# A change to a kernel

A Trainium2 kernel in Tile for eight cores. Each change is traced through the code before it is run; then its result is given, and at the end why.

## The inputs

From the reference program:

~~~python
D_MODEL = 1024
BATCH = 1
SEQ = 1024
DEPTH = 1
CHUNK = 64
D_MIX = D_MODEL
D_CONV = D_MIX // 2
CONV_GROUPS = 8
CONV_WIDTH = 31
HEAD_DIM = 64
N_HEADS = (D_MIX - D_CONV) // HEAD_DIM
N_KV = 2
GROUP = N_HEADS // N_KV
WINDOW = 128
WINDOW_CHUNKS = WINDOW // CHUNK
IN_COLS = 2 * D_CONV + N_HEADS * HEAD_DIM + 2 * N_KV * HEAD_DIM
N_EXPERTS = 32
TOP_K = 4
D_FF = D_MODEL
SWIGLU_LIMIT = 7.0
SWIGLU_ALPHA = 1.702
EXPERT_BLOCK = 128
EPS = 1e-5
kernel_name = "hybrid_conformer_swa_sink_moe_block"
_drawn_inputs = setup_float32
def setup_float32(seed: int = 0) -> dict:
    key = jax.random.key(0)
    ks = jax.random.split(key, 20)
    f32 = jnp.float32
    nrm = lambda k, shape, s: jax.random.normal(k, shape, f32) * s
    return {
        "x": nrm(ks[0], (BATCH, SEQ, D_MODEL), 1.0),
        "norm1_g": 1.0 + nrm(ks[1], (D_MODEL,), 0.02),
        "w_in": nrm(ks[2], (D_MODEL, IN_COLS), D_MODEL ** -0.5),
        "conv_w": nrm(ks[3], (CONV_WIDTH, D_CONV), CONV_WIDTH ** -0.5),
        "conv_b": nrm(ks[4], (D_CONV,), 0.02),
        "conv_ln_g": 1.0 + nrm(ks[5], (D_CONV,), 0.02),
        "conv_ln_b": nrm(ks[6], (D_CONV,), 0.02),
        "q_norm_g": 1.0 + nrm(ks[7], (HEAD_DIM,), 0.02),
        "k_norm_g": 1.0 + nrm(ks[8], (HEAD_DIM,), 0.02),
        "sinks": nrm(ks[9], (N_HEADS,), 1.0),
        "w_out": nrm(ks[10], (D_MIX, D_MODEL), D_MIX ** -0.5),
        "norm2_g": 1.0 + nrm(ks[11], (D_MODEL,), 0.02),
        "router_w": nrm(ks[12], (D_MODEL, N_EXPERTS), D_MODEL ** -0.5),
        "router_b": nrm(ks[13], (N_EXPERTS,), 0.01),
        "w1": nrm(ks[14], (N_EXPERTS, D_MODEL, 2 * D_FF), D_MODEL ** -0.5),
        "b1": nrm(ks[15], (N_EXPERTS, 2 * D_FF), 0.02),
        "w2": nrm(ks[16], (N_EXPERTS, D_FF, D_MODEL), D_FF ** -0.5),
        "b2": nrm(ks[17], (N_EXPERTS, D_MODEL), 0.02),
    }
def setup_float32(seed=0):
    import zlib
    import numpy as np
    out = dict(_drawn_inputs(seed))
    spreads = {}
    factors = {'q_norm_g': 6.055, 'k_norm_g': 3.577, 'sinks': 4.121, 'b1': 5.498, 'b2': 6.289}
    for name, (base, spread) in spreads.items():
        noise = np.random.default_rng([zlib.crc32(name.encode()), seed]).standard_normal(out[name].shape)
        drawn = base * np.exp(spread * noise) if base else spread * noise
        out[name] = __import__('jax').numpy.asarray(drawn.astype(out[name].dtype))
    for name, factor in factors.items():
        out[name] = (out[name] * factor).astype(out[name].dtype)
    return out
def setup_inputs():
    return {k: jnp.asarray(v).astype(jnp.bfloat16) for k, v in setup_float32(0).items()}
~~~

## The kernel

This version passes the check below.

~~~python
import numpy as np
import ml_dtypes
import concourse.bass as bass
from concourse import mybir
from concourse.kernels.custom_comms.mesh import (
    tile_mesh_allgather_device,
    tile_mesh_einops_device,
)
BF = mybir.dt.bfloat16
F32 = mybir.dt.float32
U32 = mybir.dt.uint32
AF = mybir.ActivationFunctionType
OP = mybir.AluOpType
AX = mybir.AxisListType
ALL = ("core_a", "core_b", "hbm")
GROUPS = [list(range(8))]
EPS = 1e-5
W = 32
NE = 4
def input_shard_spec():
    return {
        "w1": (ALL, None, None),
        "b1": (ALL, None),
        "w2": (ALL, None, None),
    }
def kernel(tc, ins, outs):
    nc = tc.nc
    out = outs[0]
    PS = bass.MemoryType.PSUM
    V, S, P, T, G = nc.vector, nc.scalar, nc.sync, nc.tensor, nc.gpsimd
    bfc = np.zeros((128, 128 + 128 + 32 + 128), np.float32)
    bfc[:, 0:128] = np.eye(128)
    bfc[:, 128:256] = np.triu(np.ones((128, 128)), 1)
    bfc[:, 256:288] = np.arange(32)[None, :]
    bfc[:, 288:416] = 1.0
    c_bf = nc.inline_tensor(bfc.astype(ml_dtypes.bfloat16), name="c_bf")
    fl = np.ones((8, 64, 1), np.float32)
    fl[0] = 0.0
    c_fl = nc.inline_tensor(fl, name="c_fl")
    mk = np.zeros((8, 128), np.float32)
    mk[0, 0:64] = -1e30
    c_mk = nc.inline_tensor(mk.astype(ml_dtypes.bfloat16), name="c_mk")
    pid = nc.sync.partition_id()
    from contextlib import ExitStack
    with ExitStack() as es:
        big = es.enter_context(tc.tile_pool(name="big", bufs=1))
        wk = es.enter_context(tc.tile_pool(name="wk", bufs=1))
        tmp = es.enter_context(tc.tile_pool(name="tmp", bufs=2))
        pa = es.enter_context(tc.tile_pool(name="pa", bufs=5, space=PS))
        pcp = es.enter_context(tc.tile_pool(name="pcp", bufs=1, space=PS))
        pt = es.enter_context(tc.tile_pool(name="pt", bufs=2, space=PS))
        def bank():
            return pa.tile([128, 512], F32, name="bank")
        def tbank():
            return pt.tile([128, 1024], BF, name="tbank")
        K48 = 49152
        R1 = K48 + 32768
        F = 2 * K48
        M = 3 * K48 + 32768
        xb = big.tile([128, 1024], BF, name="xb", offset=M)
        xa = big.tile([128, 1024], BF, name="xa", offset=F + 30720)
        P.dma_start(out=xb[:], in_=ins["x"][0, bass.ds(pid * 128, 128), :])
        hoff = (pid * 128 + 960) % 1024
        P.dma_start(out=xa[0:64, :], in_=ins["x"][0, bass.ds(hoff, 64), :])
        P.dma_start(out=xa[64:128, :], in_=ins["x"][0, bass.ds(pid * 128, 64), :])
        cb = wk.tile([128, 416], BF, name="cb")
        S.dma_start(out=cb[:], in_=c_bf[:])
        ident, tri, iota, ones = cb[:, 0:128], cb[:, 128:256], cb[:, 256:288], cb[:, 288:416]
        rowsA = wk.tile([82, 128], BF, name="rowsA")
        rowsB = wk.tile([124, 128], BF, name="rowsB")
        V.memset(rowsA[:], 0.0)
        S.dma_start(out=rowsB[:], in_=ins["conv_w"][:, :].flatten().rearrange("(r c) -> r c", c=128))
        S.dma_start(out=rowsA[0:8, :], in_=ins["norm1_g"][:].rearrange("(r c) -> r c", c=128))
        G.dma_start(out=rowsA[80:81, 0:64], in_=ins["q_norm_g"][:].rearrange("(r c) -> r c", r=1))
        G.dma_start(out=rowsA[81:82, 0:64], in_=ins["k_norm_g"][:].rearrange("(r c) -> r c", r=1))
        G.dma_start(out=rowsA[8:16, :], in_=ins["norm2_g"][:].rearrange("(r c) -> r c", c=128))
        G.dma_start(out=rowsA[16:80, :], in_=ins["b1"][:, :].flatten().rearrange("(r c) -> r c", c=128))
        w_qkv = big.tile([128, 8, 768], BF, name="w_qkv", offset=F)
        w_cv = big.tile([128, 8, 1024], BF, name="w_cv", offset=F + 12288)
        w_o = big.tile([128, 8, 1024], BF, name="w_o", offset=F + 32768)
        win = ins["w_in"].rearrange("(k p) f -> p k f", p=128)
        P.dma_start(out=w_qkv[:, 0:4, :], in_=win[:, 0:4, 1024:1792])
        P.dma_start(out=w_qkv[:, 4:8, :], in_=win[:, 4:8, 1024:1792])
        flag = wk.tile([64, 1], F32, name="flag")
        mrow = wk.tile([1, 128], BF, name="mrow")
        P.dma_start(out=flag[:], in_=c_fl[bass.ds(pid, 1), :, :].rearrange("o p f -> (o p) f"))
        P.dma_start(out=mrow[:], in_=c_mk[bass.ds(pid, 1), :])
        P.dma_start(out=w_cv[:, 0:4, :], in_=win[:, 0:4, 0:1024])
        P.dma_start(out=w_cv[:, 4:8, :], in_=win[:, 4:8, 0:1024])
        sinkr = wk.tile([128, 4], BF, name="sinkr")
        sk = ins["sinks"][:].rearrange("(a b) -> b a", b=2)
        with nc.allow_non_contiguous_dma(reason="tiny"):
            G.dma_start(out=sinkr[0:64, :], in_=sk[0:1, :].partition_broadcast(64))
            G.dma_start(out=sinkr[64:128, :], in_=sk[1:2, :].partition_broadcast(64))
        cvb = wk.tile([1, 512], BF, name="cvb")
        G.dma_start(out=cvb[:], in_=ins["conv_b"][:].rearrange("(r c) -> r c", r=1))
        lngb = big.tile([128, 2, 512], BF, name="lngb", offset=M + 14336)
        G.dma_start(out=lngb[:, 0, :], in_=ins["conv_ln_g"][:].rearrange("(r c) -> r c", r=1).partition_broadcast(128))
        G.dma_start(out=lngb[:, 1, :], in_=ins["conv_ln_b"][:].rearrange("(r c) -> r c", r=1).partition_broadcast(128))
        rwt = wk.tile([128, 8, 32], BF, name="rwt")
        G.dma_start(out=rwt[:], in_=ins["router_w"].rearrange("(k p) f -> p k f", p=128))
        rbt = wk.tile([128, 32], BF, name="rbt")
        G.dma_start(out=rbt[:], in_=ins["router_b"][:].rearrange("(r c) -> r c", r=1).partition_broadcast(128))
        b2t = big.tile([32, 1024], BF, name="b2t", offset=M + 16384)
        G.dma_start(out=b2t[:], in_=ins["b2"][:, :])
        P.dma_start(out=w_o[:], in_=ins["w_out"].rearrange("(k p) f -> p k f", p=128))
        w1t, w2t = [], []
        for e in range(NE):
            base = (e % 3) * K48
            a = big.tile([128, 8, 2048], BF, name=f"w1_{e}", offset=base)
            b = big.tile([128, 8, 1024], BF, name=f"w2_{e}", offset=base + 32768)
            w1t.append(a)
            w2t.append(b)
        def load_w1(e):
            src1 = ins["w1"][e].rearrange("(k p) f -> p k f", p=128)
            for k in range(8):
                P.dma_start(out=w1t[e][:, k, :], in_=src1[:, k, :])
        def load_w2(e):
            src2 = ins["w2"][e].rearrange("(k p) f -> p k f", p=128)
            for k in range(4):
                P.dma_start(out=w2t[e][:, 2 * k:2 * k + 2, :], in_=src2[:, 2 * k:2 * k + 2, :])
        load_w1(0)
        load_w2(0)
        load_w1(1)
        nhalf = wk.tile([128, 16], F32, name="nhalf")
        V.memset(nhalf[:], -0.5)
        onesf = wk.tile([128, 128], F32, name="onesf")
        V.memset(onesf[:], 1.0)
        identf = wk.tile([128, 128], F32, name="identf")
        V.tensor_copy(identf[:], ident)
        def mean_square(src, name):
            junk = big.tile([128, 1024], BF, name="junk", offset=F + 28672)
            ss = wk.tile([128, 1], F32, name="ss_" + name)
            S.activation(out=junk[:], in_=src, func=AF.Square, accum_out=ss[:])
            V.tensor_scalar(out=ss[:], in0=ss[:], scalar1=1.0 / 1024, scalar2=EPS, op0=OP.mult, op1=OP.add)
            r = wk.tile([128, 1], F32, name="r_" + name)
            G.tensor_tensor(out=r[:], in0=ss[:], in1=nhalf[:, 0:1], op=OP.pow)
            return ss, r
        vA = wk.tile([128, 82], F32, name="vA")
        vB = wk.tile([128, 124], BF, name="vB")
        tb = tbank()
        T.transpose(tb[:, 0:8], rowsA[0:8, :], ident[0:8, 0:8])
        g1m = wk.tile([128, 8], F32, name="g1m")
        V.tensor_scalar(out=g1m[:], in0=tb[:, 0:8], scalar1=-1.0, scalar2=None, op0=OP.add)
        uh = big.tile([128, 8, 192], BF, name="uh", offset=R1)
        ul = big.tile([128, 8, 192], BF, name="ul", offset=R1 + 3072)
        uc = big.tile([128, 8, 160], BF, name="uc", offset=R1 + 6144)
        tb = tbank()
        for k in range(8):
            T.transpose(tb[:, k * 128:(k + 1) * 128], xb[:, k * 128:(k + 1) * 128], ident)
        t3 = tb[:].rearrange("p (k c) -> p k c", k=8)
        S.activation(out=uh[:, :, 64:192], in_=t3, func=AF.Copy)
        V.tensor_tensor(out=ul[:, :, 64:192], in0=uh[:, :, 64:192], in1=g1m[:].unsqueeze(2).to_broadcast([128, 8, 128]), op=OP.mult)
        tb = tbank()
        for k in range(8):
            T.transpose(tb[:, k * 64:(k + 1) * 64], xa[0:64, k * 128:(k + 1) * 128], ident[0:64, 0:64])
        t3 = tb[:, 0:512].rearrange("p (k c) -> p k c", k=8)
        S.activation(out=uh[:, :, 0:64], in_=t3, func=AF.Copy)
        V.tensor_tensor(out=ul[:, :, 0:64], in0=uh[:, :, 0:64], in1=g1m[:].unsqueeze(2).to_broadcast([128, 8, 64]), op=OP.mult)
        V.tensor_tensor(out=uc[:], in0=uh[:, :, 32:192], in1=ul[:, :, 32:192], op=OP.add)
        msb, rb = mean_square(xb[:], "xb")
        msa, ra = mean_square(xa[:], "xa")
        psq, pskB, pskA = bank(), bank(), bank()
        for i, u in enumerate((uh, ul)):
            for k in range(8):
                f = dict(start=(i == 0 and k == 0), stop=(i == 1 and k == 7))
                T.matmul(pskB[:, 0:256], lhsT=u[:, k, 64:192], rhs=w_qkv[:, k, 512:768], **f)
                T.matmul(psq[:, 0:512], lhsT=u[:, k, 64:192], rhs=w_qkv[:, k, 0:512], **f)
                T.matmul(pskA[:, 0:256], lhsT=u[:, k, 0:128], rhs=w_qkv[:, k, 512:768], **f)
        ssq = wk.tile([128, 12], F32, name="ssq")
        sq = big.tile([128, 512], F32, name="sq", offset=M + 12288)
        sq2 = big.tile([128, 256], F32, name="sq2", offset=R1 + 15104)
        S.activation(out=sq2[:, 0:128], in_=pskA[:, 0:128], func=AF.Square)
        S.activation(out=sq2[:, 128:256], in_=pskB[:, 0:128], func=AF.Square)
        V.tensor_reduce(out=ssq[:, 8:12], in_=sq2[:].rearrange("p (h d) -> p h d", d=64), axis=AX.X, op=OP.add)
        S.activation(out=sq[:], in_=psq[:, 0:512], func=AF.Square)
        V.tensor_reduce(out=ssq[:, 0:8], in_=sq[:].rearrange("p (h d) -> p h d", d=64), axis=AX.X, op=OP.add)
        e2 = wk.tile([128, 2], F32, name="e2")
        V.tensor_scalar(out=e2[:, 0:1], in0=msa[:], scalar1=EPS, scalar2=None, op0=OP.mult)
        V.tensor_scalar(out=e2[:, 1:2], in0=msb[:], scalar1=EPS, scalar2=None, op0=OP.mult)
        rq = wk.tile([128, 12], F32, name="rq")
        V.tensor_scalar(out=ssq[:, 8:10], in0=ssq[:, 8:10], scalar1=1.0 / 64, scalar2=e2[:, 0:1], op0=OP.mult, op1=OP.add)
        V.tensor_scalar(out=ssq[:, 10:12], in0=ssq[:, 10:12], scalar1=1.0 / 64, scalar2=e2[:, 1:2], op0=OP.mult, op1=OP.add)
        V.tensor_scalar(out=ssq[:, 0:8], in0=ssq[:, 0:8], scalar1=1.0 / 64, scalar2=e2[:, 1:2], op0=OP.mult, op1=OP.add)
        G.tensor_tensor(out=rq[:, 8:12], in0=ssq[:, 8:12], in1=nhalf[:, 0:4], op=OP.pow)
        G.tensor_tensor(out=rq[:, 0:8], in0=ssq[:, 0:8], in1=nhalf[:, 0:8], op=OP.pow)
        qn = big.tile([128, 8, 64], F32, name="qn", offset=R1 + 9984)
        kn = big.tile([128, 2, 2, 64], F32, name="kn", offset=R1 + 12032)
        for i, ps in enumerate((pskA, pskB)):
            V.tensor_tensor(out=kn[:, i], in0=ps[:, 0:128].rearrange("p (h d) -> p h d", d=64),
                            in1=rq[:, 8 + 2 * i:10 + 2 * i].unsqueeze(2).to_broadcast([128, 2, 64]), op=OP.mult)
        V.tensor_tensor(out=qn[:], in0=psq[:, 0:512].rearrange("p (h d) -> p h d", d=64),
                        in1=rq[:, 0:8].unsqueeze(2).to_broadcast([128, 8, 64]), op=OP.mult)
        vv = []
        for i, (ps, r) in enumerate(((pskA, ra), (pskB, rb))):
            t = wk.tile([128, 2, 2, 64], BF, name=f"v{i}")
            S.activation(out=t[:], in_=ps[:, 128:256].rearrange("p (g d) -> p g d", g=2).unsqueeze(2).to_broadcast([128, 2, 2, 64]),
                         func=AF.Copy, scale=r[:])
            vv.append(t)
        tb = tbank()
        T.transpose(tb[:, 0:82], rowsA[:], ident[0:82, 0:82])
        T.transpose(tb[:, 128:252], rowsB[:], ident[0:124, 0:124])
        V.tensor_copy(vB[:], tb[:, 128:252])
        V.tensor_copy(vA[:], tb[:, 0:82])
        g2T = vA[:, 8:16]
        gqk = wk.tile([64, 1], F32, name="gqk")
        V.tensor_scalar(out=gqk[:], in0=vA[0:64, 80:81], scalar1=vA[0:64, 81:82], scalar2=0.125, op0=OP.mult, op1=OP.mult)
        sinkf = wk.tile([128, 4], F32, name="sinkf")
        V.tensor_copy(sinkf[:], sinkr[:])
        kT = big.tile([64, 2, 2, 128], F32, name="kT", offset=R1 + 4096)
        qT = big.tile([64, 2, 8, 64], F32, name="qT", offset=R1)
        tk = bank()
        for i in range(4):
            T.transpose(tk[0:64, i * 128:(i + 1) * 128], kn[:, i // 2, i % 2, :], identf[:])
        V.tensor_scalar(out=kT[:].rearrange("p a g c -> p (a g c)"), in0=tk[0:64, 0:512], scalar1=gqk[:], scalar2=None, op0=OP.mult)
        for hh in range(2):
            tq = bank()
            for h in range(4):
                T.transpose(tq[0:64, h * 128:(h + 1) * 128], qn[:, hh * 4 + h, :], identf[:])
            S.activation(out=qT[:, :, hh * 4:(hh + 1) * 4, :].rearrange("p c h t -> p h c t"),
                         in_=tq[0:64, :].rearrange("p (h c t) -> p h c t", h=4, c=2), func=AF.Copy)
        dgb = wk.tile([128, 128], F32, name="dgb")
        dga = wk.tile([64, 64], F32, name="dga")
        V.tensor_scalar(out=dgb[:], in0=identf[:], scalar1=rb[:], scalar2=0.5, op0=OP.mult, op1=OP.mult)
        V.tensor_scalar(out=dga[:], in0=identf[0:64, 0:64], scalar1=ra[0:64, :], scalar2=0.5, op0=OP.mult, op1=OP.mult)
        V.tensor_scalar(out=dga[:], in0=dga[:], scalar1=flag[:], scalar2=None, op0=OP.mult)
        pb = bank()
        T.matmul(pb[:, 32:160], lhsT=onesf[:], rhs=dgb[:], start=True, stop=True)
        T.matmul(pb[:, 0:32], lhsT=onesf[0:64, :], rhs=dga[:, 32:64], start=True, stop=True)
        rbh = wk.tile([128, 160], F32, name="rbh")
        S.activation(out=rbh[:], in_=pb[:, 0:160], func=AF.Copy)
        z = big.tile([128, 4, 160], BF, name="z", offset=R1 + 8704)
        for cp in range(2):
            pv, pg = bank(), bank()
            for part, ps in enumerate((pv, pg)):
                for c2 in range(2):
                    col = part * 512 + (cp * 2 + c2) * 128
                    for k in range(8):
                        T.matmul(ps[:, c2 * 160:(c2 + 1) * 160], lhsT=w_cv[:, k, col:col + 128], rhs=uc[:, k, :],
                                 start=(k == 0), stop=(k == 7))
            gs = big.tile([128, 2, 160], F32, name=f"gs{cp}", offset=F + 9216 + 1280 * cp)
            rb2 = rbh[:].unsqueeze(1).to_broadcast([128, 2, 160])
            V.tensor_tensor(out=gs[:], in0=pg[:, 0:320].rearrange("p (c t) -> p c t", c=2), in1=rb2, op=OP.mult)
            S.activation(out=gs[:], in_=gs[:], func=AF.Tanh)
            V.scalar_tensor_tensor(out=gs[:], in0=gs[:], scalar=1.0, in1=rb2, op0=OP.add, op1=OP.mult)
            V.tensor_tensor(out=z[:, cp * 2:cp * 2 + 2, :], in0=gs[:], in1=pv[:, 0:320].rearrange("p (c t) -> p c t", c=2), op=OP.mult)
        mx = wk.tile([128, 2, 4], F32, name="mx")
        nmx = wk.tile([128, 2, 4], F32, name="nmx")
        den = wk.tile([128, 2, 4], F32, name="den")
        esk = wk.tile([128, 2, 4], F32, name="esk")
        ex = big.tile([128, 2, 4, 128], BF, name="ex", offset=R1 + 13056)
        pn = big.tile([128, 2, 4, 128], BF, name="pn", offset=R1 + 6144)
        pT = big.tile([128, 2, 4, 128], BF, name="pT", offset=R1 + 9984)
        mixT = big.tile([128, 8, 128], BF, name="mixT", offset=M + 2048)
        scs = [bank(), bank()]
        for c in range(2):
            sc = scs[c]
            for hp in range(4):
                o = sc[:, hp * 128:(hp + 1) * 128]
                T.matmul(o, lhsT=qT[:, c, 2 * hp:2 * hp + 2, :], rhs=kT[:, c, hp // 2, :], start=True, stop=(c == 1))
                if c == 0:
                    T.matmul(o, lhsT=ones[0:1, :], rhs=mrow[:], start=False, stop=True)
            V.tensor_reduce(out=mx[:, c, :], in_=sc[:].rearrange("p (h c) -> p h c", h=4), axis=AX.X, op=OP.max)
            V.tensor_tensor(out=mx[:, c, :], in0=mx[:, c, :], in1=sinkf[:], op=OP.max)
            V.tensor_scalar(out=nmx[:, c, :], in0=mx[:, c, :], scalar1=-1.0, scalar2=None, op0=OP.mult)
            for hp in range(4):
                S.activation(out=ex[:, c, hp, :], in_=sc[:, hp * 128:(hp + 1) * 128], func=AF.Exp,
                             bias=nmx[:, c, hp:hp + 1], accum_out=den[:, c, hp:hp + 1])
            V.tensor_tensor(out=esk[:, c, :], in0=nmx[:, c, :], in1=sinkf[:], op=OP.add)
            S.activation(out=esk[:, c, :], in_=esk[:, c, :], func=AF.Exp)
            V.tensor_tensor(out=den[:, c, :], in0=den[:, c, :], in1=esk[:, c, :], op=OP.add)
            V.reciprocal(out=den[:, c, :], in_=den[:, c, :])
            V.tensor_tensor(out=pn[:, c], in0=ex[:, c], in1=den[:, c, :].unsqueeze(2).to_broadcast([128, 4, 128]), op=OP.mult)
            tb = tbank()
            for hp in range(4):
                T.transpose(tb[:, hp * 128:(hp + 1) * 128], pn[:, c, hp, :], ident)
            S.activation(out=pT[:, c].rearrange("p a b -> p (a b)"), in_=tb[:, 0:512], func=AF.Copy)
            ov = bank()
            for hp in range(4):
                T.matmul(ov[:, hp * 128:(hp + 1) * 128], lhsT=vv[c][:, hp // 2, :, :], rhs=pT[:, c, hp, :], start=True, stop=True)
            for h2 in range(2):
                V.tensor_copy(mixT[h2 * 64:(h2 + 1) * 64, 4:8, c * 64:(c + 1) * 64],
                              ov[h2 * 64:(h2 + 1) * 64, :].rearrange("p (h a t) -> p h a t", h=4, a=2)[:, :, h2, :])
        diag = big.tile([128, 4, 31, 128], BF, name="diag", offset=3 * K48)
        vB3 = vB[:].rearrange("p (t c) -> p c t", c=4)
        for ct in range(4):
            for t0 in range(0, 31, 4):
                tn = min(4, 31 - t0)
                eng = V if ct == 0 or (ct == 1 and t0 < 16) else G
                eng.tensor_tensor(
                    out=diag[:, ct, t0:t0 + tn, :],
                    in0=ident.unsqueeze(1).to_broadcast([128, tn, 128]),
                    in1=vB3[:, ct, t0:t0 + tn].unsqueeze(2).to_broadcast([128, tn, 128]),
                    op=OP.mult,
                )
        pc = pcp.tile([128, 512], F32, name="pc")
        T.matmul(pc[:], lhsT=ones[0:1, :], rhs=cvb[:], start=True, stop=False)
        for ct in range(4):
            for tap in range(31):
                T.matmul(pc[:, ct * 128:(ct + 1) * 128], lhsT=z[:, ct, 2 + tap:130 + tap], rhs=diag[:, ct, tap, :],
                         start=False, stop=(ct == 3 and tap == 30))
        st = wk.tile([128, 6], F32, name="st")
        V.bn_stats(out=st[:], in_=pc[:])
        mv = wk.tile([128, 2], F32, name="mv")
        V.bn_aggr(out=mv[:], in_=st[:])
        rl = wk.tile([128, 1], F32, name="rl")
        V.tensor_scalar(out=rl[:], in0=mv[:, 1:2], scalar1=EPS, scalar2=None, op0=OP.add)
        G.tensor_tensor(out=rl[:], in0=rl[:], in1=nhalf[:, 0:1], op=OP.pow)
        y1 = big.tile([128, 512], F32, name="y1", offset=F)
        th = big.tile([128, 512], F32, name="th", offset=F + 2048)
        zs = big.tile([128, 512], BF, name="zs", offset=F + 4096)
        V.scalar_tensor_tensor(out=y1[:], in0=pc[:], scalar=mv[:, 0:1], in1=lngb[:, 0, :], op0=OP.subtract, op1=OP.mult)
        V.scalar_tensor_tensor(out=y1[:], in0=y1[:], scalar=rl[:], in1=lngb[:, 1, :], op0=OP.mult, op1=OP.add)
        S.activation(out=th[:], in_=y1[:], func=AF.Tanh, scale=0.5)
        V.scalar_tensor_tensor(out=zs[:], in0=th[:], scalar=1.0, in1=y1[:], op0=OP.add, op1=OP.mult)
        tb = tbank()
        for ct in range(4):
            T.transpose(tb[:, ct * 128:(ct + 1) * 128], zs[:, ct * 128:(ct + 1) * 128], ident)
        S.activation(out=mixT[:, 0:4, :].rearrange("p a b -> p (a b)"), in_=tb[:, 0:512], func=AF.Copy, scale=0.5)
        load_w2(1)
        h = big.tile([128, 1024], F32, name="h", offset=M + 4096)
        ph = [bank(), bank()]
        for i, k in enumerate([4, 5, 6, 7, 0, 1, 2, 3]):
            for n in range(2):
                T.matmul(ph[n][:], lhsT=mixT[:, k, :], rhs=w_o[:, k, n * 512:(n + 1) * 512], start=(i == 0), stop=(i == 7))
        for n in range(2):
            V.tensor_tensor(out=h[:, n * 512:(n + 1) * 512], in0=ph[n][:], in1=xb[:, n * 512:(n + 1) * 512], op=OP.add)
        rwf = wk.tile([128, 8, 32], F32, name="rwf")
        V.tensor_tensor(out=rwf[:], in0=rwt[:], in1=g2T.unsqueeze(2).to_broadcast([128, 8, 32]), op=OP.mult)
        hT = big.tile([128, 8, 128], F32, name="hT", offset=F + 5120)
        for n in range(2):
            ps = bank()
            for k in range(4):
                T.transpose(ps[:, k * 128:(k + 1) * 128], h[:, (n * 4 + k) * 128:(n * 4 + k + 1) * 128], identf[:])
            dst = hT[:, n * 4:(n + 1) * 4, :].rearrange("p a b -> p (a b)")
            if n == 0:
                S.activation(out=dst, in_=ps[:], func=AF.Copy)
            else:
                V.tensor_copy(dst, ps[:])
        ms2, r2 = mean_square(h[:], "h")
        pl = bank()
        for k in range(8):
            T.matmul(pl[:, 0:32], lhsT=hT[:, k, :], rhs=rwf[:, k, :], start=(k == 0), stop=(k == 7))
        vn = big.tile([128, 1024], BF, name="vn", offset=M + 8192)
        lg = wk.tile([128, 32], F32, name="lg")
        V.scalar_tensor_tensor(out=lg[:], in0=pl[:, 0:32], scalar=r2[:], in1=rbt[:], op0=OP.mult, op1=OP.add)
        m8 = wk.tile([128, 8], F32, name="m8")
        V.max(out=m8[:], in_=lg[:])
        i8 = wk.tile([128, 8], U32, name="i8")
        V.max_index(out=i8[:], in_max=m8[:], in_values=lg[:])
        i8f = wk.tile([128, 8], F32, name="i8f")
        V.tensor_copy(i8f[:], i8[:])
        oh = wk.tile([128, 32, 4], F32, name="oh")
        V.tensor_tensor(out=oh[:], in0=iota.unsqueeze(2).to_broadcast([128, 32, 4]),
                        in1=i8f[:, 0:4].unsqueeze(1).to_broadcast([128, 32, 4]), op=OP.is_equal)
        msk = wk.tile([128, 32], F32, name="msk")
        V.tensor_reduce(out=msk[:], in_=oh[:], axis=AX.X, op=OP.add)
        mskb = wk.tile([128, 32], BF, name="mskb")
        V.tensor_copy(mskb[:], msk[:])
        pr = bank()
        T.matmul(pr[:, 0:32], lhsT=tri, rhs=mskb[:], start=True, stop=True)
        rk = wk.tile([128, 32], F32, name="rk")
        V.tensor_scalar(out=rk[:], in0=msk[:], scalar1=-1000.0, scalar2=1000.0, op0=OP.mult, op1=OP.add)
        V.tensor_tensor(out=rk[:], in0=rk[:], in1=pr[:, 0:32], op=OP.add)
        sel = big.tile([128, 32, W], BF, name="sel", offset=M + 10240)
        V.tensor_tensor(out=sel[:], in0=iota.unsqueeze(1).to_broadcast([128, 32, W]),
                        in1=rk[:].unsqueeze(2).to_broadcast([128, 32, W]), op=OP.is_equal)
        S.activation(out=vn[:], in_=h[:], func=AF.Copy, scale=r2[:])
        recvs = []
        for kh in range(2):
            send = big.tile([128, 8, 4, 128], BF, name=f"send{kh}", offset=3 * K48 + 8192 * kh)
            recv = big.tile([128, 8, 4, 128], BF, name=f"recv{kh}", offset=3 * K48 + 16384 + 8192 * kh)
            recvs.append(recv)
            for kk in range(4):
                k = kh * 4 + kk
                for n in range(2):
                    ps = bank()
                    T.matmul(ps[:], lhsT=vn[:, k * 128:(k + 1) * 128], rhs=sel[:, n * 16:(n + 1) * 16, :], start=True, stop=True)
                    dst = send[:, n * 4:(n + 1) * 4, kk, :]
                    src = ps[:].rearrange("p (s c) -> p s c", s=4)
                    if n == 0:
                        V.tensor_scalar(out=dst, in0=src, scalar1=g2T[:, k:k + 1], scalar2=None, op0=OP.mult)
                    else:
                        S.activation(out=dst, in_=src, func=AF.Copy, scale=g2T[:, k:k + 1])
            tile_mesh_einops_device(tc, recv[:].rearrange("p s k c -> p s (k c)"),
                                    send[:].rearrange("p s k c -> p (s k c)"),
                                    rearrange="R p (S c) -> S p R c", replica_groups=GROUPS)
        ge = wk.tile([128, 32], F32, name="ge")
        nm = wk.tile([128, 1], F32, name="nm")
        V.tensor_scalar(out=nm[:], in0=m8[:, 0:1], scalar1=-1.0, scalar2=None, op0=OP.mult)
        S.activation(out=ge[:], in_=lg[:], func=AF.Exp, bias=nm[:])
        load_w1(2)
        load_w2(2)
        gm = wk.tile([128, 32], F32, name="gm")
        gs = wk.tile([128, 1], F32, name="gsum")
        V.scalar_tensor_tensor(out=gm[:], in0=ge[:], scalar=1.0, in1=msk[:], op0=OP.mult, op1=OP.mult, accum_out=gs[:])
        V.reciprocal(out=gs[:], in_=gs[:])
        gt = wk.tile([128, 32], BF, name="gt")
        V.tensor_scalar(out=gt[:], in0=gm[:], scalar1=gs[:], scalar2=None, op0=OP.mult)
        cT = big.tile([128, 8, 8, 16], BF, name="cT", offset=M + 2048)
        sel4 = sel[:].rearrange("p (R e) (h r) -> p h e R r", e=4, h=2)
        gth3 = gt[:].rearrange("p (R e) -> p e R", e=4)
        for hh in range(2):
            V.tensor_tensor(out=cT[:, hh * 4:(hh + 1) * 4, :, :], in0=sel4[:, hh],
                            in1=gth3.unsqueeze(3).to_broadcast([128, 4, 8, 16]), op=OP.mult)
        cmb = big.tile([128, 8, 128], BF, name="cmb", offset=M)
        tb = tbank()
        for f in range(8):
            T.transpose(tb[:, f * 128:(f + 1) * 128], cT[:, f, :, :].rearrange("p a b -> p (a b)"), ident)
        V.tensor_copy(cmb[:].rearrange("p a b -> p (a b)"), tb[:])
        gT = wk.tile([32, 128], BF, name="gT")
        tb = tbank()
        T.transpose(tb[0:32, 0:128], gt[:], ident)
        V.tensor_copy(gT[:], tb[0:32, 0:128])
        b1l = wk.tile([128, 64], F32, name="b1l")
        V.tensor_scalar(out=b1l[:], in0=vA[:, 16:80], scalar1=1.0, scalar2=None, op0=OP.add)
        ysend = [big.tile([128, 8, 512], BF, name=f"ysend{n}", offset=3 * K48 + 8192 * n) for n in range(2)]
        for e in range(NE):
            act = big.tile([128, 8, 2, 8, 16], BF, name="act", offset=M + 12288)
            for j in range(8):
                ps = bank()
                for part in range(2):
                    col = part * 1024 + j * 128
                    for k in range(8):
                        T.matmul(ps[:, part * 256:(part + 1) * 256], lhsT=w1t[e][:, k, col:col + 128],
                                 rhs=recvs[k // 4][:, :, k % 4, e * 32:(e + 1) * 32], start=(k == 0), stop=(k == 7))
                bc = 16 + e * 16 + j
                xl = tmp.tile([128, 256], BF, name="xl")
                S.activation(out=xl[:], in_=ps[:, 256:512], func=AF.Identity, bias=b1l[:, e * 16 + 8 + j:e * 16 + 9 + j])
                xg = tmp.tile([128, 256], BF, name="xg")
                V.tensor_scalar(out=xg[:], in0=ps[:, 0:256], scalar1=vA[:, bc:bc + 1], scalar2=7.0, op0=OP.add, op1=OP.min)
                sg = tmp.tile([128, 256], BF, name="sg")
                S.activation(out=sg[:], in_=xg[:], func=AF.Sigmoid, scale=1.702)
                V.tensor_scalar(out=xl[:], in0=xl[:], scalar1=8.0, scalar2=-6.0, op0=OP.min, op1=OP.max)
                V.tensor_tensor(out=xl[:], in0=xl[:], in1=xg[:], op=OP.mult)
                V.tensor_tensor(out=act[:, j].rearrange("p h s r -> p s h r"), in0=sg[:].rearrange("p (s h r) -> p s h r", s=8, h=2),
                                in1=xl[:].rearrange("p (s h r) -> p s h r", s=8, h=2), op=OP.mult)
            if e == 0:
                load_w1(3)
                load_w2(3)
            for n in range(2):
                for hh in range(2):
                    ps = bank()
                    for j in range(8):
                        T.matmul(ps[:], lhsT=act[:, j, hh, :, :], rhs=w2t[e][:, j, n * 512:(n + 1) * 512],
                                 start=(j == 0), stop=(j == 7))
                    dst = ysend[n][:, hh * 4 + e, :]
                    if hh == 0:
                        V.tensor_copy(dst, ps[:])
                    else:
                        S.activation(out=dst, in_=ps[:], func=AF.Copy)
        outv = out[0].rearrange("(r p) f -> p r f", p=128)
        yr, ob, every = [], [], []
        for n in range(2):
            yr.append(big.tile([128, 8, 512], BF, name=f"yr{n}", offset=K48 + 8192 * n))
            tile_mesh_einops_device(tc, yr[n][:], ysend[n][:], rearrange="R (S r) f c -> S (R r) f c", replica_groups=GROUPS)
        for n in range(2):
            ob = big.tile([128, 512], BF, name=f"ob{n}", offset=3 * K48 + 16384 + 1024 * n)
            ps = bank()
            T.matmul(ps[:], lhsT=gT[:], rhs=b2t[:, n * 512:(n + 1) * 512], start=True, stop=False)
            for f in range(8):
                T.matmul(ps[:], lhsT=cmb[:, f, :], rhs=yr[n][:, f, :], start=False, stop=(f == 7))
            V.tensor_tensor(out=ob[:], in0=ps[:], in1=h[:, n * 512:(n + 1) * 512], op=OP.add)
            every = big.tile([128, 8, 512], BF, name=f"every{n}", offset=K48 + 16384 + 8192 * n)
            tile_mesh_allgather_device(tc, every[:], ob[:], "R p f -> S p R f", replica_groups=GROUPS)
            P.dma_start(out=outv[:, :, n * 512:(n + 1) * 512], in_=every[:])
~~~

## The check

Each version is built for the chip and then run in the instruction-level simulator with its race detector on. The run must end, and the outputs must be finite and agree with the reference within bounds. A version can fail by a data race, a semaphore race, a deadlock, NaN or inf, wrong values, a read of memory that it has not written, or a refusal by the build. The simulator fills memory that was never written with NaN and refuses most reads of bytes that still belong to an earlier tile. Tile gives a tile its slot at its first write; tiles of one tag take their slots in the order in which the code first writes them, while other ready work may be reordered; a deadlock over slots is found when the kernel is built.

## Change 1, to the kernel above

~~~diff
--- before.py
+++ after.py
@@ -9,6 +9,8 @@
 BF = mybir.dt.bfloat16
 F32 = mybir.dt.float32
 U32 = mybir.dt.uint32
+I32 = mybir.dt.int32
+ET = mybir.EngineType
 AF = mybir.ActivationFunctionType
 OP = mybir.AluOpType
 AX = mybir.AxisListType
@@ -41,6 +43,7 @@
     mk[0, 0:64] = -1e30
     c_mk = nc.inline_tensor(mk.astype(ml_dtypes.bfloat16), name="c_mk")
     pid = nc.sync.partition_id()
+    pidv = nc.vector.partition_id()
     from contextlib import ExitStack
     with ExitStack() as es:
         big = es.enter_context(tc.tile_pool(name="big", bufs=1))
@@ -113,7 +116,7 @@
             w2t.append(b)
         def load_w1(e):
             src1 = ins["w1"][e].rearrange("(k p) f -> p k f", p=128)
-            for k in range(8):
+            for k in (3, 4, 5, 6, 0, 1, 2, 7) if e == 2 else range(8):
                 P.dma_start(out=w1t[e][:, k, :], in_=src1[:, k, :])
         def load_w2(e):
             src2 = ins["w2"][e].rearrange("(k p) f -> p k f", p=128)
@@ -124,7 +127,7 @@
         load_w1(1)
         nhalf = wk.tile([128, 16], F32, name="nhalf")
         V.memset(nhalf[:], -0.5)
-        onesf = wk.tile([128, 128], F32, name="onesf")
+        onesf = big.tile([128, 128], F32, name="onesf", offset=3 * K48 + 32256)
         V.memset(onesf[:], 1.0)
         identf = wk.tile([128, 128], F32, name="identf")
         V.tensor_copy(identf[:], ident)
@@ -219,7 +222,7 @@
                 T.transpose(tq[0:64, h * 128:(h + 1) * 128], qn[:, hh * 4 + h, :], identf[:])
             S.activation(out=qT[:, :, hh * 4:(hh + 1) * 4, :].rearrange("p c h t -> p h c t"),
                          in_=tq[0:64, :].rearrange("p (h c t) -> p h c t", h=4, c=2), func=AF.Copy)
-        dgb = wk.tile([128, 128], F32, name="dgb")
+        dgb = big.tile([128, 128], F32, name="dgb", offset=F + 11776)
         dga = wk.tile([64, 64], F32, name="dga")
         V.tensor_scalar(out=dgb[:], in0=identf[:], scalar1=rb[:], scalar2=0.5, op0=OP.mult, op1=OP.mult)
         V.tensor_scalar(out=dga[:], in0=identf[0:64, 0:64], scalar1=ra[0:64, :], scalar2=0.5, op0=OP.mult, op1=OP.mult)
@@ -325,7 +328,7 @@
                 T.matmul(ph[n][:], lhsT=mixT[:, k, :], rhs=w_o[:, k, n * 512:(n + 1) * 512], start=(i == 0), stop=(i == 7))
         for n in range(2):
             V.tensor_tensor(out=h[:, n * 512:(n + 1) * 512], in0=ph[n][:], in1=xb[:, n * 512:(n + 1) * 512], op=OP.add)
-        rwf = wk.tile([128, 8, 32], F32, name="rwf")
+        rwf = big.tile([128, 8, 32], F32, name="rwf", offset=F + 9216)
         V.tensor_tensor(out=rwf[:], in0=rwt[:], in1=g2T.unsqueeze(2).to_broadcast([128, 8, 32]), op=OP.mult)
         hT = big.tile([128, 8, 128], F32, name="hT", offset=F + 5120)
         for n in range(2):
@@ -350,7 +353,7 @@
         V.max_index(out=i8[:], in_max=m8[:], in_values=lg[:])
         i8f = wk.tile([128, 8], F32, name="i8f")
         V.tensor_copy(i8f[:], i8[:])
-        oh = wk.tile([128, 32, 4], F32, name="oh")
+        oh = big.tile([128, 32, 4], F32, name="oh", offset=3 * K48 + 31744)
         V.tensor_tensor(out=oh[:], in0=iota.unsqueeze(2).to_broadcast([128, 32, 4]),
                         in1=i8f[:, 0:4].unsqueeze(1).to_broadcast([128, 32, 4]), op=OP.is_equal)
         msk = wk.tile([128, 32], F32, name="msk")
@@ -366,10 +369,16 @@
         V.tensor_tensor(out=sel[:], in0=iota.unsqueeze(1).to_broadcast([128, 32, W]),
                         in1=rk[:].unsqueeze(2).to_broadcast([128, 32, W]), op=OP.is_equal)
         S.activation(out=vn[:], in_=h[:], func=AF.Copy, scale=r2[:])
+        pcn = bank()
+        T.matmul(pcn[:, 0:32], lhsT=ones, rhs=mskb[:], start=True, stop=True)
+        cntm = wk.tile([128, 32], BF, name="cntm")
+        V.tensor_copy(cntm[:], pcn[:, 0:32])
+        cnta = wk.tile([128, 8, 32], BF, name="cnta")
+        tile_mesh_allgather_device(tc, cnta[:], cntm[:], "R p f -> S p R f", replica_groups=GROUPS)
         recvs = []
         for kh in range(2):
-            send = big.tile([128, 8, 4, 128], BF, name=f"send{kh}", offset=3 * K48 + 8192 * kh)
-            recv = big.tile([128, 8, 4, 128], BF, name=f"recv{kh}", offset=3 * K48 + 16384 + 8192 * kh)
+            send = big.tile([128, 8, 4, 128], BF, name=f"send{kh}", offset=F + 12288 + 8192 * kh)
+            recv = big.tile([128, 8, 4, 128], BF, name=f"recv{kh}", offset=3 * K48 + 8192 * kh)
             recvs.append(recv)
             for kk in range(4):
                 k = kh * 4 + kk
@@ -385,6 +394,20 @@
             tile_mesh_einops_device(tc, recv[:].rearrange("p s k c -> p s (k c)"),
                                     send[:].rearrange("p s k c -> p (s k c)"),
                                     rearrange="R p (S c) -> S p R c", replica_groups=GROUPS)
+        c4 = wk.tile([1, 8, 4], F32, name="c4")
+        pr0 = wk.tile([1, 12, 4], F32, name="pr0")
+        pr1 = wk.tile([1, 12, 4], F32, name="pr1")
+        V.memset(pr0[:], 0.0)
+        V.memset(pr1[:], 0.0)
+        V.tensor_scalar(out=c4[:], in0=cnta[0:1, :, bass.ds(pidv * 4, 4)], scalar1=float(W), scalar2=None, op0=OP.min)
+        V.tensor_copy(pr0[:, 5:12, :], c4[:, 0:7, :])
+        V.tensor_tensor(out=pr1[:, 4:12, :], in0=pr0[:, 4:12, :], in1=pr0[:, 3:11, :], op=OP.add)
+        V.tensor_tensor(out=pr0[:, 4:12, :], in0=pr1[:, 4:12, :], in1=pr1[:, 2:10, :], op=OP.add)
+        V.tensor_tensor(out=pr1[:, 4:12, :], in0=pr0[:, 4:12, :], in1=pr0[:, 0:8, :], op=OP.add)
+        oi = wk.tile([1, 9, 4], I32, name="oi")
+        V.tensor_copy(oi[:, 0:8, :], pr1[:, 4:12, :])
+        V.tensor_tensor(out=pr0[:, 0:1, :], in0=pr1[:, 11:12, :], in1=c4[:, 7:8, :], op=OP.add)
+        V.tensor_scalar(out=oi[:, 8:9, :], in0=pr0[:, 0:1, :], scalar1=16.0, scalar2=None, op0=OP.max)
         ge = wk.tile([128, 32], F32, name="ge")
         nm = wk.tile([128, 1], F32, name="nm")
         V.tensor_scalar(out=nm[:], in0=m8[:, 0:1], scalar1=-1.0, scalar2=None, op0=OP.mult)
@@ -414,16 +437,41 @@
         V.tensor_copy(gT[:], tb[0:32, 0:128])
         b1l = wk.tile([128, 64], F32, name="b1l")
         V.tensor_scalar(out=b1l[:], in0=vA[:, 16:80], scalar1=1.0, scalar2=None, op0=OP.add)
-        ysend = [big.tile([128, 8, 512], BF, name=f"ysend{n}", offset=3 * K48 + 8192 * n) for n in range(2)]
+        ysend = []
+        xc = big.tile([128, 8, NE, 256], BF, name="xc", offset=3 * K48 + 16384)
+        actc = big.tile([128, 8, 256], BF, name="actc", offset=M + 8192)
+        actw = big.tile([128, 8, 2, 8, 16], BF, name="actw", offset=M + 12288)
+        G.memset(xc[:], 0.0)
+        G.memset(actc[:], 0.0)
+        bounds = dict(min_val=0, max_val=256 - W, skip_runtime_bounds_check_because="sums of at most 7 counts clamped to 32")
+        nb = dict(min_val=16, max_val=256, skip_runtime_bounds_check_because="sum of 8 counts clamped to 32")
+        def compact(e):
+            _, offs = nc.values_load_multi_w_load_instructions(oi[0:1, 0:8, e], engines=[ET.DVE], **bounds)
+            for s in range(8):
+                for kh in range(2):
+                    V.tensor_copy(xc[:, kh * 4:(kh + 1) * 4, e, bass.ds(offs[s], W)], recvs[kh][:, s, :, e * W:(e + 1) * W])
+            return offs
+        def spread(offs, jh):
+            for s in range(8):
+                V.tensor_copy(actw[:, jh * 4:(jh + 1) * 4, :, s, :],
+                              actc[:, jh * 4:(jh + 1) * 4, bass.ds(offs[s], W)].rearrange("p j (h r) -> p j h r", h=2))
+        offs = {0: compact(0)}
         for e in range(NE):
-            act = big.tile([128, 8, 2, 8, 16], BF, name="act", offset=M + 12288)
+            sr = {}
+            for eng, et in ((T, ET.PE),):
+                _, (nv,) = nc.values_load_multi_w_load_instructions(oi[0:1, 8:9, e], engines=[et], **nb)
+                eng.move_shape([eng.shape_register(0)], [[(1, nv)]])
+                sr[et] = eng.shape_register(0)
+            def dyn(ap, et):
+                return ap.shape_from_register(sr[et])
+            PEt, At, Vt = ET.PE, ET.Activation, ET.DVE
             for j in range(8):
                 ps = bank()
                 for part in range(2):
                     col = part * 1024 + j * 128
                     for k in range(8):
-                        T.matmul(ps[:, part * 256:(part + 1) * 256], lhsT=w1t[e][:, k, col:col + 128],
-                                 rhs=recvs[k // 4][:, :, k % 4, e * 32:(e + 1) * 32], start=(k == 0), stop=(k == 7))
+                        T.matmul(dyn(ps[:, part * 256:(part + 1) * 256], PEt), lhsT=w1t[e][:, k, col:col + 128],
+                                 rhs=dyn(xc[:, k, e, :], PEt), start=(k == 0), stop=(k == 7))
                 bc = 16 + e * 16 + j
                 xl = tmp.tile([128, 256], BF, name="xl")
                 S.activation(out=xl[:], in_=ps[:, 256:512], func=AF.Identity, bias=b1l[:, e * 16 + 8 + j:e * 16 + 9 + j])
@@ -433,22 +481,30 @@
                 S.activation(out=sg[:], in_=xg[:], func=AF.Sigmoid, scale=1.702)
                 V.tensor_scalar(out=xl[:], in0=xl[:], scalar1=8.0, scalar2=-6.0, op0=OP.min, op1=OP.max)
                 V.tensor_tensor(out=xl[:], in0=xl[:], in1=xg[:], op=OP.mult)
-                V.tensor_tensor(out=act[:, j].rearrange("p h s r -> p s h r"), in0=sg[:].rearrange("p (s h r) -> p s h r", s=8, h=2),
-                                in1=xl[:].rearrange("p (s h r) -> p s h r", s=8, h=2), op=OP.mult)
+                V.tensor_tensor(out=actc[:, j, :], in0=sg[:], in1=xl[:], op=OP.mult)
+                if j == 4:
+                    spread(offs[e], 0)
+                if e == 0 and j in (1, 3, 6):
+                    offs[(1, 3, 6).index(j) + 1] = compact((1, 3, 6).index(j) + 1)
+            spread(offs[e], 1)
             if e == 0:
                 load_w1(3)
                 load_w2(3)
+                ysend = [big.tile([128, 8, 512], BF, name=f"ysend{n}", offset=3 * K48 + 8192 * n) for n in range(2)]
+            wb = [bank() for _ in range(4)]
+            for jh in range(2):
+                for n in range(2):
+                    for hh in range(2):
+                        for j in range(jh * 4, jh * 4 + 4):
+                            T.matmul(wb[n * 2 + hh][:], lhsT=actw[:, j, hh, :, :], rhs=w2t[e][:, j, n * 512:(n + 1) * 512],
+                                     start=(j == 0), stop=(j == 7))
             for n in range(2):
                 for hh in range(2):
-                    ps = bank()
-                    for j in range(8):
-                        T.matmul(ps[:], lhsT=act[:, j, hh, :, :], rhs=w2t[e][:, j, n * 512:(n + 1) * 512],
-                                 start=(j == 0), stop=(j == 7))
                     dst = ysend[n][:, hh * 4 + e, :]
                     if hh == 0:
-                        V.tensor_copy(dst, ps[:])
+                        V.tensor_copy(dst, wb[n * 2 + hh][:])
                     else:
-                        S.activation(out=dst, in_=ps[:], func=AF.Copy)
+                        S.activation(out=dst, in_=wb[n * 2 + hh][:], func=AF.Copy)
         outv = out[0].rearrange("(r p) f -> p r f", p=128)
         yr, ob, every = [], [], []
         for n in range(2):
~~~

### Trace

1. Hunks in order.
 - I32, ET and `pidv` (partition id on VectorE) are added.
 - `load_w1(2)` takes k in order 3,4,5,6,0,1,2,7.
 - `onesf`, `dgb`, `rwf` and `oh` move from `wk` to fixed offsets in `big`.
 - A count matmul `pcn` (one `bank`), then `cntm`, `cnta` and a new allgather.
 - `send` moves to F+12288 and `recv` to 3*K48.
 - A prefix sum over counts: `c4`, `pr0`, `pr1`, `oi`.
 - `xc`, `actc`, `actw`, with `compact` and `spread` at register offsets.
 - A shape register on TensorE sets the column count of the w1 matmuls to `nv`.
 - `ysend` tiles are created after expert 0's first half.
 - The w2 matmuls use four banks `wb`, split in `jh` halves.

2. Moved small tiles. `diag` is 4*31*128*2 = 31744 bytes from 3*K48. `oh` takes 31744..32256 and `onesf` 32256..32768, which is where M starts, so the three are disjoint. `dgb` at F+11776..12288 follows `gs1` (10496..11776); that range belonged to `w_qkv`, whose last readers are the q/k/v matmuls written earlier. `rwf` at F+9216..10240 starts where `hT` (5120..9216) ends, and the old `gs0` there has been consumed into `z`. All are written whole before being read.

3. Exchange buffers. `send0` and `send1` cover F+12288..28672, exactly the old `w_cv`, last read by the conv input matmuls. `junk` starts at F+28672. `w1_2` row k occupies F+4096k, so k = 3..6 overlay the sends and k = 7 overlays `junk`; the loads come after both exchanges in the code, and Tile orders overlapping tiles. `recv0` and `recv1` occupy 3*K48..+16384, over the dead `diag`. Does `xc` collide? It has 8*4*256*2 = 16384 bytes from +16384, ending at +32768, over `oh` and `onesf`, both finished. Disjoint from `recv`.

4. `ysend` overlays `recv`. The last reads of `recv` are in `compact(3)`, called at e = 0, j = 6; `ysend` is first written after that. `ob` overlays `xc` only after the last expert. These orders come from data and overlap.

5. `actc` is 4096 bytes at M+8192, covering `vn` and `sel`. `sel` is last read by the `cT` products, before `G.memset(actc[:], 0.0)`. `actw` fills M+12288..16384, up to `b2t`. GpSimd writes SBUF only in both memsets, which is legal.

6. Prefix sum. `pr0[5..11] = c[0..6]` with index 4 zero. The shifts by 1, 2 and 4 read slots 3, 2..3 and 0..3, all zeroed by the memsets. Then `oi[s]` is the sum of c[0..s-1], and `oi[8]` adds c[7], raised to at least 16. Counts up to 128 are exact in bf16. The largest offset is 7*32 = 224, so `bass.ds(offs[s], W)` stays below 256.

7. `compact` by hand. For s = 0, 32 columns go to offset 0, of which c[0] are real. For s = 1, the 32 columns start at c[0] and replace the zero tail. For s = 7, the tail ends at or below 256. The total is the real tokens, with zeros after them. `spread` takes 32 columns from each offset; slots beyond c[s] hold other tokens, but `cmb` is zero for them. This holds if the extra values are finite.

8. Banks for w2. `wb` claims four of five slots of tag `bank`, each first written in creation order; earlier `ps` banks are freed by ScalarE and VectorE readers that need nothing from `wb`. No cycle appears. Each `wb` has a bank to itself, so the start at j = 0 clears no neighbour's bits.

9. The w1 matmul. `T.matmul(dyn(ps[:, part * 256:(part + 1) * 256], PEt), ... rhs=dyn(xc[:, k, e, :], PEt)` streams `nv` columns. There are 1024 tokens * 4 choices over 32 experts, a mean of 128 per expert, and clamping only lowers this. For a typical nv = 128, part 0 writes columns 0..127 and part 1 writes 256..383. Columns 128..255 and 384..511 of this `ps` get no write.

10. Who reads them? `S.activation(out=xl[:], in_=ps[:, 256:512], ...)` and `V.tensor_scalar(out=xg[:], in0=ps[:, 0:256], ...)` read all 256 columns. Neither has `dyn`; `At` and `Vt` are assigned but unused, and the loop loads a shape on `ET.PE` alone. Does anything fill the rest? No memset of `ps` is printed. The start flag clears written bits and not data, per the Trainium skill's PSUM page, and leaves unwritten columns alone.

11. What lies there? `bank` has five rotating slots, so at e = 0, j = 0 the slot last held another tile, such as a send product of 512 columns. Numerically that data would be finite, and step 7 shows it gets zero weight. So wrong values need not follow, nor NaN unless the slot is marked unwritten. But the bytes still belong to the earlier tile, and the simulator refuses such a read. `G.memset(actc[:], 0.0)` does not help: `V.tensor_tensor(out=actc[:, j, :], in0=sg[:], in1=xl[:]...)` overwrites all 256 columns.

12. Remaining places. All four experts reuse `shape_register(0)`, and up to 32 offset registers live on VectorE. Whether Tile orders `move_shape` after the previous expert's matmuls, and how many registers fit, is not in the printed lines; the Trainium skill does not say. The matmul operands themselves are legal: N up to 256, fp32 output, one bank.

13. Weighing. The layout, the prefix sum and the slot order hold. The one certain fault in the printed lines is the full-width read of a bank whose tail was not written whenever nv < 256, met at e = 0, j = 0 on every schedule. It is expected to show as a refused read of another tile's bytes. The doubt is whether ownership follows the actual column count or the full access pattern; in the latter case finite leftovers with zero weight would pass.

Verdict before the run: it reads memory that it has not written, or goes out of bounds (chance of passing: 36 in 100).

### Result

The version read memory that it had not written, or went out of bounds.

~~~text
concourse.bass_interp.WorkerFailure: Worker process crashed during simulation: 1 (exit code 1), 2 (exit code 1), 3 (exit code 1), 4 (exit code 1), 5 (exit code 1), 6 (exit code 1), 7 (exit code 1), 8 (exit code 1)
Worker 1 raised RuntimeError: Attempt to read data for psum tensor bank_936 (id: 49) accessed memory that's potentially conflicting with
- bank_821 (line 56, id: 44)
(The other workers' errors are in this exception's `raised`, and on stderr.)
~~~

## Trying a fix

Steps 9 to 11 found it: `bank_936`, whose matmuls stream only `nv` columns, is read full width while its tail still belongs to `bank_821`, created at line 56, `bank`'s tile call. Every column read needs a write; one memset before the matmuls supplies it and keeps the short stream.

~~~diff
--- before.py
+++ after.py
@@ -468,4 +468,5 @@
             for j in range(8):
                 ps = bank()
+                V.memset(ps[:], 0.0)
                 for part in range(2):
                     col = part * 1024 + j * 128
~~~

The memset gives all 512 columns to the new tile before TensorE overwrites `nv` of each half, so `xl`, `xg`, `sg` and `actc` become finite and written throughout, and `cmb` gives surplus slots zero weight. VectorE now makes the first write of each `ps`, which adds a dependency on slots shared with `wb`; its order should still close no cycle. Register offsets or the reused shape register may hide a second fault. Chance of passing: 77 in 100.

The patched version passed the check.

The run confirms that once `V.memset(ps[:], 0.0)` writes all 512 columns, the full-width reads are accepted and the outputs agree; the patched version was not run on a chip. The patch cures the fault and keeps the `nv`-column matmuls. The first matmul into each expert-loop `ps` now waits for VectorE. No further place needs mending.

## Why change 1 failed

In most reads, a reader may touch only columns written under its own tile. Before the change, the matmuls into each half of `ps` had 256 columns, as many as ScalarE and VectorE read, so no tail was left. The rule comes from the simulator's refusal to read an earlier tile's bytes.

On a chip, the Trainium skill's PSUM page says unwritten bytes keep their old data, readable by VectorE and ScalarE. Without the memset, stale columns reach `actc` columns at or beyond `nv`, and only slots that `sel`, through `cmb`, weights with zero. Finite leftovers would cancel, while a NaN or inf that reached `actc` would survive the multiplication by zero. Which bytes a chip would hold there was not run.

The trace in hindsight. The verdict before the run was right, and steps 9 to 11 decided it. Step 11's example of an earlier holder at e = 0, j = 0, "a send product of 512 columns", fits the code: after `pcn` the send loops take sixteen `bank` tiles from the five slots, and no other `bank` is taken before that tile. The message's two names do not confirm it.

The result settles step 13's doubt: ownership follows the columns really written. Step 12's doubt about reusing `shape_register(0)` rested on behaviour not printed. The patched version keeps that reuse on TensorE and the offset registers on VectorE, and its pass shows no fault there in the simulator.

To carry over. When a matmul's column count becomes a runtime value, check that every reader of its PSUM tile is cut to the same count, with initialised tails for later full-width readers, or that the tile's remaining columns are written first.
